# A change to a kernel

A Trainium2 kernel in Tile for eight cores. Each change is traced through the code before it is run; then its result is given, and at the end why.

## The inputs

From the reference program:

~~~python
D_MODEL = 2048
BATCH = 1
SEQ = 512
DEPTH = 1
HEAD_DIM = 128
SB_HEADS = 6
SB_WIDTH = SB_HEADS * HEAD_DIM
SC_GROUPS = 4
SC_WIDTH = SC_GROUPS * HEAD_DIM
GDN_HEADS = 6
GDN_WIDTH = GDN_HEADS * HEAD_DIM
D_MIX = SB_WIDTH + SC_WIDTH + GDN_WIDTH
SC_CONV = 3
GDN_CONV = 4
GDN_CHUNK = 64
SB_BLOCK = 128
D_FF = 4 * D_MODEL
RMS_EPS = 1e-6
L2_EPS = 1e-6
IN_DIM = 3 * SB_WIDTH + 3 * SC_WIDTH + 3 * GDN_WIDTH + GDN_WIDTH + 2 * GDN_HEADS
kernel_name = "hybrid_sb_conv_gdn_block"
_drawn_inputs = setup_float32
def setup_float32(seed: int = 0) -> dict:
    key = jax.random.key(0)
    ks = jax.random.split(key, 14)
    f32 = jnp.float32
    x = jax.random.normal(ks[0], (BATCH, SEQ, D_MODEL), f32)
    norm1_w = 1.0 + 0.02 * jax.random.normal(ks[1], (DEPTH, D_MODEL), f32)
    w_in = jax.random.normal(ks[2], (DEPTH, D_MODEL, IN_DIM), f32) * D_MODEL ** -0.5
    sc_conv_w = jax.random.normal(ks[3], (DEPTH, SC_CONV, SC_WIDTH), f32) * SC_CONV ** -0.5
    gdn_conv_w = jax.random.normal(ks[4], (DEPTH, GDN_CONV, 3 * GDN_WIDTH), f32) * GDN_CONV ** -0.5
    gdn_a_log = jnp.log(jax.random.uniform(ks[5], (DEPTH, GDN_HEADS), f32, 1.0, 16.0))
    dt = jnp.exp(jax.random.uniform(ks[6], (DEPTH, GDN_HEADS), f32, np.log(1e-3), np.log(1e-1)))
    gdn_dt_bias = dt + jnp.log(-jnp.expm1(-dt))
    gdn_norm_w = 1.0 + 0.02 * jax.random.normal(ks[7], (DEPTH, HEAD_DIM), f32)
    w_out = jax.random.normal(ks[8], (DEPTH, D_MIX, D_MODEL), f32) * D_MIX ** -0.5
    norm2_w = 1.0 + 0.02 * jax.random.normal(ks[9], (DEPTH, D_MODEL), f32)
    w_up = jax.random.normal(ks[10], (DEPTH, D_MODEL, D_FF), f32) * D_MODEL ** -0.5
    w_down = jax.random.normal(ks[11], (DEPTH, D_FF, D_MODEL), f32) * D_FF ** -0.5
    final_norm_w = 1.0 + 0.02 * jax.random.normal(ks[12], (D_MODEL,), f32)
    return {"x": x, "norm1_w": norm1_w, "w_in": w_in, "sc_conv_w": sc_conv_w,
            "gdn_conv_w": gdn_conv_w, "gdn_a_log": gdn_a_log, "gdn_dt_bias": gdn_dt_bias,
            "gdn_norm_w": gdn_norm_w, "w_out": w_out, "norm2_w": norm2_w, "w_up": w_up,
            "w_down": w_down, "final_norm_w": final_norm_w}
def setup_float32(seed=0):
    import zlib
    import numpy as np
    out = dict(_drawn_inputs(seed))
    spreads = {}
    factors = {'norm1_w': 2.745,
     'gdn_a_log': 3.216,
     'gdn_norm_w': 30.075,
     'norm2_w': 11.215,
     'final_norm_w': 8.488}
    for name, (base, spread) in spreads.items():
        noise = np.random.default_rng([zlib.crc32(name.encode()), seed]).standard_normal(out[name].shape)
        drawn = base * np.exp(spread * noise) if base else spread * noise
        out[name] = __import__('jax').numpy.asarray(drawn.astype(out[name].dtype))
    for name, factor in factors.items():
        out[name] = (out[name] * factor).astype(out[name].dtype)
    return out
def setup_inputs():
    return {k: jnp.asarray(v).astype(jnp.bfloat16) for k, v in setup_float32(0).items()}
~~~

## The kernel

This version passes the check below. Parts that the changes do not touch are left out, as marked.

~~~python
import numpy as np
import ml_dtypes
from concourse import mybir
import concourse.bass as bass
BF = mybir.dt.bfloat16
F32 = mybir.dt.float32
U16 = mybir.dt.uint16
ALU = mybir.AluOpType
ACT = mybir.ActivationFunctionType
GROUPS = [list(range(8))]
def input_shard_spec():
    ax = ("core_a", "core_b", "hbm")
    return {
        "w_out": (None, None, ax),
        "w_up": (None, None, ax),
        "w_down": (None, ax, None),
    }
def _consts():
    i = np.arange(128)
    r, c = i[:, None], i[None, :]
    mats = {}
    mats["ident"] = (r == c)
# ... lines 23 to 34 left out
def kernel(tc, ins, outs):
    E = mybir.EngineType
    with (
        tc.sbuf_pool(name="sb", bufs=1) as sb,
        tc.psum_pool(name="ps", bufs=8) as pp,
    ):
        with tc.manual_schedule(engines={E.SP, E.Pool, E.PE}):
            rest = _mixer(tc, ins, outs, sb, pp)
        with tc.manual_schedule(engines={E.PE, E.Activation, E.DVE, E.Pool, E.SP}):
            rest()
def _mixer(tc, ins, outs, sb, pp):
    nc = tc.nc
    why = "pid is in range(8), so the value is in range for every core"
    def within(v, lo, hi):
        return nc.s_assert_within(v, lo, hi, skip_runtime_bounds_check_because=why)
# ... lines 50 to 53 left out
    def psum(name, dt=F32):
        n = 512 if dt == F32 else 1024
        return pp.tile([128, n], dt, name=name, tag="ps")
    def bcast(dst, srct, **kw):
        with tc.collective(replica_groups=GROUPS, shared_outs=[dst], sems=1) as cc:
            inc = cc.remote_dma_broadcast_einops(dst, srct, remote_sem=cc.sems[0], **kw)
            cc.wait_inc(cc.sems[0], inc, acquire=[dst])
# ... lines 61 to 64 left out
    cm = sb.tile([128, nconst, 128], BF, name="cm")
    C = {n: cm[:, k, :] for k, n in enumerate(names)}
    ident = C["ident"]
    nc.sync.dma_start(out=cm[:, 0:3, :], in_=cview[:, 0:3, :])
    prow1 = sb.tile([16, 128], BF, name="prow1")
    xp = []
    for j in range(4):
        if j % 2 == 0:
            xt_ = sb.tile([128, 2, 4, 512], BF, name="x%d" % j, tag="A%d" % (j // 2))
        xp.append(xt_[:, j % 2])
    def load_x(j):
        nc.sync.dma_start(out=xp[j], in_=x[0, :, 512 * j:512 * j + 512].rearrange("(b p) c -> p b c", p=128))
    load_x(0)
    nc.sync.dma_start(out=prow1[:], in_=ins["norm1_w"][0, :].rearrange("(k p) -> k p", p=128))
    pid = nc.partition_id()
    isB = within(pid // 6, 0, 1)
# ... lines 81 to 84 left out
    wtok = sb.tile([128, 16, 130], BF, name="wtok", tag="wtok")
    wab = sb.tile([128, 16, 12], BF, name="wab")
    wt = [None] * 6
    for t in (1, 0, 4, 5, 2, 3):
        if t in (1, 4, 2):
            wpair = sb.tile([128, 2, 16, 128], BF, name="wp%d" % t, tag="wp%d" % {1: 0, 4: 1, 2: 2}[t])
        wt[t] = wpair[:, 0 if t in (1, 4, 2) else 1]
    def woff(t):
        return within(hh * 128 + offA[t] + isB * (offB[t] - 512 - offA[t]), 0, 6796)
    def load_w(dst, off, j, n=4):
        nc.sync.dma_start(out=dst[:, n * j:n * j + n, 0:128], in_=w_in[0, 128 * n * j:128 * n * (j + 1), bass.ds(off, 128)].rearrange("(k p) c -> p k c", p=128))
    tokoff = within(hh * 128 + 1536, 0, 6796)
    off1 = woff(1)
    load_w(wt[1], off1, 0)
    load_x(1)
    load_w(wtok, tokoff, 0)
    nc.sync.dma_start(out=wab[:], in_=w_in[0, :, 6912:6924].rearrange("(k p) c -> p k c", p=128))
    load_w(wt[1], off1, 1)
    load_x(2)
    load_w(wtok, tokoff, 1)
    load_w(wt[1], off1, 2)
    load_x(3)
    load_w(wtok, tokoff, 2)
    load_w(wt[1], off1, 3)
    load_w(wtok, tokoff, 3)
    for t in (0, 2, 4, 3, 5):
        off = woff(t)
        for j in range(2):
            load_w(wt[t], off, j, 8)
        if t == 0:
            nc.sync.dma_start(out=cm[:, 3:nconst, :], in_=cview[:, 3:nconst, :])
    xo = sb.tile([128, 4, 256], BF, name="xo")
    nc.sync.dma_start(out=xo[:], in_=x[0, :, bass.ds(pid * 256, 256)].rearrange("(b p) c -> p b c", p=128))
    wout = sb.tile([128, 16, 256], BF, name="wout")
    nc.sync.dma_start(out=wout[:], in_=ins["w_out"][0].rearrange("(k p) c -> p k c", p=128))
    fw8 = sb.tile([8, 256], BF, name="fw8")
    nc.sync.dma_start(out=fw8[:], in_=ins["final_norm_w"][:].rearrange("(c e) -> c e", e=256))
    wup = sb.tile([128, 16, 1024], BF, name="wup")
    for q in range(4):
        nc.sync.dma_start(out=wup[:, :, 256 * q:256 * q + 256], in_=ins["w_up"][0, :, 256 * q:256 * q + 256].rearrange("(k p) c -> p k c", p=128))
    hTt = [sb.tile([128, 8, 512], BF, name="hT%d" % u, tag="A%d" % (2 + u)) for u in range(2)]
    def hT(k):
        return hTt[k // 8][:, k % 8, :]
    NR = 12 + 6 + 1 + 2
    prow = sb.tile([NR, 128], BF, name="prow")
    gcw = ins["gdn_conv_w"]
    abp = sb.tile([128, 2], BF, name="abp")
    for t in (1, 0, 2):
        nc.gpsimd.dma_start(out=prow[4 * t:4 * t + 4, :], in_=gcw[0, :, bass.ds(hh * 128 + t * 768, 128)])
    nc.gpsimd.dma_start(out=abp[:, 0:1], in_=ins["gdn_a_log"][0:1, bass.ds(hh, 1)].to_broadcast((128, 1)))
    nc.gpsimd.dma_start(out=abp[:, 1:2], in_=ins["gdn_dt_bias"][0:1, bass.ds(hh, 1)].to_broadcast((128, 1)))
    for t in range(2):
        nc.gpsimd.dma_start(out=prow[12 + 3 * t:15 + 3 * t, :], in_=ins["sc_conv_w"][0, :, bass.ds(sg * 128 + t * 256, 128)])
    nc.gpsimd.dma_start(out=prow[18:19, :], in_=ins["gdn_norm_w"][:, :])
    nc.gpsimd.dma_start(out=prow[19:21, :], in_=ins["norm2_w"][0, bass.ds(pid * 256, 256)].rearrange("(k p) -> k p", p=128))
    def const_tile(shape, v, name, dt=F32, eng=nc.vector):
        t = sb.tile(shape, dt, name=name)
        eng.memset(t[:], v)
        return t
# ... lines 144 to 149 left out
    wz = sb.tile([128, 512], BF, name="wz", tag="h3")
    nc.vector.memset(wz[:], 0.0)
    c13 = const_tile([128, 128], 2.0 ** -13, "c13", BF)
    predi = sb.tile([128, 1], F32, name="predi")
    pm = sb.tile([128, 256], U16, name="pm")
    iot = sb.tile([128, 8], F32, name="iot")
# ... lines 156 to 160 left out
    for t in range(3):
        ut[t] = sb.tile([128, 515], BF, name="u%d" % t)
# ... lines 163 to 168 left out
    pc1 = sb.tile([128, 16], F32, name="pc1")
    nc.vector.tensor_copy(pc1[:], p1p[:, 0:16])
    st = sb.tile([128, 4, 4], F32, name="st")
    tps = []
    kps = []
    def stats(j):
        for tb in range(4):
            jq = sb.tile([128, 512], BF, name="jq", tag="f%d" % tb)
            if tb % 2 == 0:
                nc.scalar.activation(jq[:], xp[j][:, tb, :], ACT.Square, accum_out=st[:, tb, j:j + 1])
            else:
                nc.vector.scalar_tensor_tensor(jq[:], xp[j][:, tb, :], 1.0, xp[j][:, tb, :], ALU.mult, ALU.mult, accum_out=st[:, tb, j:j + 1])
    def xpose(j):
        for g in range(2):
            xtp = psum("xtp", BF)
            for kk in range(2):
                for tb in range(4):
                    nc.tensor.transpose(xtp[:, kk * 512 + tb * 128:kk * 512 + tb * 128 + 128], xp[j][:, tb, (2 * g + kk) * 128:(2 * g + kk + 1) * 128], ident)
            for kk in range(2):
                k = 4 * j + 2 * g + kk
                if kk == 0:
                    nc.vector.tensor_scalar(hT(k), xtp[:, kk * 512:(kk + 1) * 512], pc1[:, k:k + 1], None, ALU.mult)
                else:
                    nc.scalar.activation(hT(k), xtp[:, kk * 512:(kk + 1) * 512], ACT.Copy, scale=pc1[:, k:k + 1])
    def key(j):
        if j == 0:
            kps.append(psum("kps"))
        for k in range(4 * j, 4 * j + 4):
            nc.tensor.matmul(kps[0][:], wt[1][:, k, :], hT(k), start=(k == 0), stop=(k == 15))
    def tok(j):
        if j == 0:
            for i in range(2):
                nc.vector.tensor_copy(wtok[:, :, 128 + i:129 + i], wab[:, :, bass.ds(hh + 6 * i, 1)])
            tps.extend(psum("tps%d" % tb) for tb in range(4))
        for k in range(4 * j, 4 * j + 4):
            for tb in range(4):
                nc.tensor.matmul(tps[tb][:, 0:130], hT(k)[:, tb * 128:(tb + 1) * 128], wtok[:, k, :], start=(k == 0), stop=(k == 15))
    xpose(0)
    stats(0)
    key(0)
    xpose(1)
    stats(1)
    tok(0)
    key(1)
    xpose(2)
    stats(2)
    tok(1)
    key(2)
    stats(3)
    xpose(3)
    pcolp = psum("pcolp", BF)
    nc.tensor.transpose(pcolp[:, 0:NR], prow[:], ident[0:NR, 0:NR])
    pcol = sb.tile([128, NR], F32, name="pcol")
    nc.vector.tensor_copy(pcol[:], pcolp[:, 0:NR])
    tok(2)
    key(3)
    rsum = sb.tile([128, 4], F32, name="rsum")
    nc.vector.tensor_reduce(rsum[:], st[:], mybir.AxisListType.X, ALU.add)
    r1 = sb.tile([128, 4], F32, name="r1")
    nc.scalar.activation(r1[:], rsum[:], ACT.Ln, bias=e6[:], scale=1.0 / 2048)
    nc.scalar.activation(r1[:], r1[:], ACT.Exp, scale=-0.5)
    rhl = sb.tile([128, 2, 4], BF, name="rhl")
    nc.vector.tensor_copy(rhl[:, 0, :], r1[:])
    nc.vector.tensor_tensor(rhl[:, 1, :], r1[:], rhl[:, 0, :], ALU.subtract)
    rdg = []
    for u in range(2):
        rd = sb.tile([128, 4, 128], BF, name="rdg%d" % u, tag="h%d" % u)
        nc.vector.tensor_tensor(rd[:], ident.unsqueeze(1).to_broadcast((128, 4, 128)), rhl[:, u, :].unsqueeze(2).to_broadcast((128, 4, 128)), ALU.mult)
        rdg.append(rd)
    rbp = psum("rbp")
    for u in range(2):
        nc.tensor.matmul(rbp[:], ones[:], rdg[u][:].rearrange("p a b -> p (a b)"), start=(u == 0), stop=(u == 1))
    rbc = sb.tile([128, 512], F32, name="rbc")
    nc.scalar.copy(rbc[:], rbp[:])
    tok(3)
    diag = sb.tile([128, 12, 128], BF, name="diag")
    for k in (4, 5, 6, 7, 0, 1, 2, 3, 8, 9, 10, 11):
        eng = nc.vector if 4 <= k < 8 else nc.gpsimd
        eng.tensor_scalar(diag[:, k, :], ident, pcol[:, k:k + 1], None, ALU.mult)
    nea = sb.tile([128, 1], F32, name="nea")
    nc.scalar.activation(nea[:], abp[:, 0:1], ACT.Exp)
    dtb = sb.tile([128, 1], F32, name="dtb")
    nc.vector.tensor_copy(dtb[:], abp[:, 1:2])
    nc.vector.tensor_tensor(ut[1][:, 3:515], kps[0][:], rbc[:], ALU.mult)
    ab = sb.tile([128, 2, 4], F32, name="ab")
# ... lines 254 to 256 left out
    g1 = sb.tile([128, 4], F32, name="g1")
    nc.vector.tensor_scalar(g1[:], ab[:, 0, :], dtb[:, 0:1], 30.0, ALU.add, ALU.min)
    nc.scalar.activation(g1[:], g1[:], ACT.Exp)
    nc.scalar.activation(g1[:], g1[:], ACT.Ln, bias=one[:])
    gg = sb.tile([128, 4], F32, name="gg")
    nc.vector.scalar_tensor_tensor(gg[:], ab[:, 0, :], dtb[:, 0:1], g1[:], ALU.add, ALU.max)
    nc.vector.tensor_scalar(gg[:], gg[:], nea[:, 0:1], None, ALU.mult)
    ghl = sb.tile([128, 2, 4], BF, name="ghl")
    nc.vector.tensor_copy(ghl[:, 0, :], gg[:])
    nc.vector.tensor_tensor(ghl[:, 1, :], gg[:], ghl[:, 0, :], ALU.subtract)
    G = []
    for u in range(2):
        gt = sb.tile([128, 4, 128], BF, name="G%d" % u, tag="h%d" % u)
        nc.vector.tensor_tensor(
            gt[:], C["triu"].unsqueeze(1).to_broadcast((128, 4, 128)),
            ghl[:, u, :].unsqueeze(2).to_broadcast((128, 4, 128)), ALU.mult)
        G.append(gt)
    beta = sb.tile([128, 4], F32, name="beta")
    nc.scalar.activation(beta[:], ab[:, 1, :], ACT.Exp, scale=-1.0)
    sv = sb.tile([128, 4, 128], BF, name="sv")
    for tb in range(4):
        nc.scalar.activation(sv[:, tb, :], tps[tb][:, 0:128], ACT.Copy, scale=r1[:, tb:tb + 1])
    work = []
    def fill(n):
        for _ in range(min(n, len(work))):
            work.pop(0)()
    def queue_proj(t, done, h=None):
        box = []
        sl = slice(0, 512) if h is None else slice(h * 256, (h + 1) * 256)
        n = sl.stop - sl.start
        def mm(k):
            if k == 0:
                box.append(psum("proj%d" % t))
            nc.tensor.matmul(box[0][:, 0:n], wt[t][:, k, :], hT(k)[:, sl], start=(k == 0), stop=(k == 15))
            if k == 15:
                done(box[0], sl)
        for k in range(16):
            work.append(lambda k=k: mm(k))
    def conv(t):
        ps = psum("conv%d" % t)
        for i in range(4):
            nc.tensor.matmul(ps[:], diag[:, 4 * t + i, :], ut[t][:, i:i + 512], start=(i == 0), stop=(i == 3))
        return ps
    def sigmoid(src, name, n=512):
        e = sb.tile([128, n], F32, name=name, tag="acc")
        nc.scalar.activation(e[:], src, ACT.Exp, scale=-1.0)
        nc.vector.tensor_scalar(e[:], e[:], 1e30, None, ALU.min)
        nc.scalar.activation(e[:], e[:], ACT.Ln, bias=one[:])
        nc.scalar.activation(e[:], e[:], ACT.Exp, scale=-1.0)
        return e
    def silu(cp, dst, name):
        e = sigmoid(cp[:], "e" + name)
        nc.vector.tensor_tensor(dst, cp[:], e[:], ALU.mult)
    def evac_u(t):
        return lambda ps, sl: nc.vector.tensor_tensor(ut[t][:, 3:515], ps[:], rbc[:], ALU.mult)
    sq_ = sb.tile([128, 512], BF, name="sbq")
    sk_ = sb.tile([128, 512], BF, name="sbk")
    zraw = sb.tile([128, 512], BF, name="zraw")
    def evac_sq(ps, sl):
        nc.vector.scalar_tensor_tensor(sq_[:], ps[:], 128.0 ** -0.5, rbc[:], ALU.mult, ALU.mult)
    def evac_sk(ps, sl):
        nc.vector.tensor_tensor(sk_[:, sl], ps[:, 0:256], rbc[:, sl], ALU.mult)
        nc.vector.tensor_tensor(ysc[0][:, sl], accs[0][:, sl], sk_[:, sl], ALU.mult)
    def evac_z(ps, sl):
        nc.vector.tensor_tensor(zraw[:, sl], ps[:, 0:256], rbc[:, sl], ALU.mult)
        sz = sigmoid(zraw[:, sl], "ez", 256)
        nc.vector.scalar_tensor_tensor(zg[:, sl], zraw[:, sl], pcol[:, 18:19], sz[:], ALU.mult, ALU.mult)
        nc.vector.tensor_tensor(ysc[1][:, sl], accs[1][:, sl], zraw[:, sl], ALU.mult)
    ysc = [sb.tile([128, 512], BF, name="ysc%d" % j) for j in range(2)]
    accs = [None, None]
    zg = sb.tile([128, 512], BF, name="zg")
    queue_proj(0, evac_u(0))
    queue_proj(2, evac_u(2))
    queue_proj(4, evac_sq)
    fill(4)
    cp = conv(1)
    kT = sb.tile([128, 512], BF, name="kT")
    silu(cp, kT[:], "k")
    nc.vector.tensor_scalar(beta[:], beta[:], 1e30, 1.0, ALU.min, ALU.add)
    nc.vector.reciprocal(beta[:], beta[:])
    fill(7)
    dN = psum("dN")
    for c in range(4):
        for u in range(2):
            nc.tensor.matmul(dN[:, c * 128:(c + 1) * 128], G[u][:, c, :], C["sgt"], start=(u == 0), stop=(u == 1))
    Ds = sb.tile([128, 4, 128], BF, name="Ds", tag="h2")
# ... lines 343 to 350 left out
            nc.tensor.matmul(smp[:, 4 * n:4 * n + 4], m, ghl[:, u, :], start=(u == 0), stop=(u == 1))
    eg = sb.tile([128, 12], F32, name="eg")
    nc.scalar.activation(eg[:], smp[:, 0:12], ACT.Exp)
    fill(4)
    ksq = sb.tile([128, 512], BF, name="ksq", tag="ksq")
    nc.scalar.activation(ksq[:], kT[:], ACT.Square)
    kkp = psum("kkp")
# ... lines 358 to 362 left out
    ssk = sb.tile([128, 4], F32, name="ssk")
    nc.vector.tensor_scalar(ssk[:], ssp[:, 0:4], 1e-6, None, ALU.add)
    nrk2 = sb.tile([128, 4], F32, name="nrk2")
    nc.vector.reciprocal(nrk2[:], ssk[:])
    nc.vector.scalar_tensor_tensor(nrk2[:], nrk2[:], -1.0, beta[:], ALU.mult, ALU.mult)
    nM = sb.tile([128, 4, 128], BF, name="nM", tag="h3")
    for c in range(4):
        nc.vector.scalar_tensor_tensor(nM[:, c, :], kkp[:, c * 128:(c + 1) * 128], nrk2[:, c:c + 1], Ds[:, c, :], ALU.mult, ALU.mult)
    fill(4)
    DTi = sb.tile([128, 4, 128], BF, name="DTi")
    nc.scalar.activation(DTi[:].rearrange("p a b -> p (a b)"), dT[:], ACT.Exp)
    nc.gpsimd.tensor_tensor(DTi[:], DTi[:], C["triu"].unsqueeze(1).to_broadcast((128, 4, 128)), ALU.mult)
# ... lines 375 to 377 left out
    ebc = sb.tile([128, 512], BF, name="ebc")
    nc.scalar.activation(ebc[:], bcp[:], ACT.Exp)
    ktp = psum("ktp", BF)
    for c in range(4):
        nc.tensor.transpose(ktp[:, c * 128:(c + 1) * 128], kT[:, c * 128:(c + 1) * 128], ident)
    kbs = sb.tile([128, 4], F32, name="kbs")
    nkb = sb.tile([128, 4, 128], BF, name="nkb")
    kdc = sb.tile([128, 4, 128], BF, name="kdc")
    ktv = ktp[:, 0:512].rearrange("p (c d) -> p c d", c=4)
    fill(6)
    TT = [None, None]
    Tn = [None, None]
    qT = sb.tile([128, 512], BF, name="qT")
    qsq = sb.tile([128, 512], BF, name="qsq")
    qd = sb.tile([128, 512], BF, name="qd")
    AT = sb.tile([128, 4, 128], BF, name="AT")
    vT = sb.tile([128, 512], BF, name="vT", tag="ksq")
    vb = sb.tile([128, 4, 128], BF, name="vb")
    rk = sb.tile([128, 4], F32, name="rk")
    for s in (1, 2, 4, 8, 16, 32, 64):
        Rs = []
        for pr in range(2):
            rp = psum("rp")
            for c in range(2):
                sl = slice(c * 128, (c + 1) * 128)
                rhs = ident if s == 1 else TT[pr][:, c, :]
                nc.tensor.matmul(rp[:, sl], ident, ident, start=True, stop=False)
                nc.tensor.matmul(rp[:, sl], nM[:, 2 * pr + c, :], rhs, start=False, stop=True)
            R = sb.tile([128, 2, 128], BF, name="R_%d_%d" % (s, pr), tag="R%d" % pr, bufs=2)
            nc.vector.tensor_tensor(
                R[:], rp[:, 0:256].rearrange("p (c d) -> p c d", c=2),
                C["lv%d" % s].unsqueeze(1).to_broadcast((128, 2, 128)), ALU.mult)
            Rs.append(R)
            fill(1)
        if s == 1:
            nc.vector.tensor_tensor(kbs[:], nrk2[:], eg[:, 0:4], ALU.mult)
# ... lines 414 to 416 left out
        for pr in range(2):
            R = Rs[pr]
# ... lines 419 to 428 left out
            else:
                nt = sb.tile([128, 2, 128], BF, name="TT_%d_%d" % (s, pr), tag="TT%d" % pr, bufs=2)
                nc.scalar.copy(nt[:].rearrange("p a b -> p (a b)"), tp[:, 0:256])
                TT[pr] = nt
            if s < 64:
                nt2 = sb.tile([128, 2, 128], BF, name="T_%d_%d" % (s, pr), tag="T%d" % pr, bufs=2)
# ... lines 435 to 453 left out
        if s == 32:
            vtp = psum("vtp", BF)
            for c in range(4):
                nc.tensor.transpose(vtp[:, c * 128:(c + 1) * 128], vT[:, c * 128:(c + 1) * 128], ident)
            nc.vector.tensor_tensor(vb[:], vtp[:, 0:512].rearrange("p (c d) -> p c d", c=4), rk[:].unsqueeze(2).to_broadcast((128, 4, 128)), ALU.mult)
    fill(len(work))
    nWT = sb.tile([128, 4, 128], BF, name="nWT")
    for pr in range(2):
        wp = psum("wp")
        for c in range(2):
            nc.tensor.matmul(wp[:, c * 128:(c + 1) * 128], nkb[:, 2 * pr + c, :], TT[pr][:, c, :], start=True, stop=True)
        nc.scalar.copy(nWT[:, 2 * pr:2 * pr + 2, :].rearrange("p a b -> p (a b)"), wp[:, 0:256])
    def sc_acc(j, a0, a1):
        ch = sb.tile([128, 514], BF, name="ch%d" % j, tag="ch")
        nc.gpsimd.memset(ch[:, 0:2], 0.0)
        nc.gpsimd.tensor_tensor(ch[:, 2:514], a0, a1, ALU.mult)
        acc = sb.tile([128, 512], F32, name="acc%d" % j)
        tmp = sb.tile([128, 512], F32, name="tmp%d" % j, tag="tmp")
        scl = 128.0 ** 0.5 if j == 1 else 1.0
        nc.gpsimd.tensor_scalar(acc[:], ch[:, 0:512], pcol[:, 12 + 3 * j:13 + 3 * j], scl, ALU.mult, ALU.mult)
        for i in (1, 2):
            nc.gpsimd.tensor_scalar(tmp[:], ch[:, i:i + 512], pcol[:, 12 + 3 * j + i:13 + 3 * j + i], scl, ALU.mult, ALU.mult)
            nc.gpsimd.tensor_tensor(acc[:], acc[:], tmp[:], ALU.add)
        return acc
    accs[0] = sc_acc(0, ut[0][:, 3:515], ut[1][:, 3:515])
    accs[1] = sc_acc(1, sq_[:], ut[2][:, 3:515])
    for h in range(2):
        queue_proj(3, evac_z, h)
        queue_proj(5, evac_sk, h)
    BANKS = [(0, (0, 1)), (1, (0, 1)), (1, (2, 3))]
    zt, spt, wT = [], [], []
    def sb_z(bi):
        h, kbs_ = BANKS[bi]
        z = psum("z%d" % bi)
        zt.append(z)
        n = 0
        for i, kb in enumerate(kbs_):
            q0 = max(kb * 128, h * 256)
            w = (h + 1) * 256 - q0
            nc.tensor.matmul(z[:, n:n + w], sk_[:, kb * 128:(kb + 1) * 128], sq_[:, q0:q0 + w], start=(i == 0), stop=False, skip_group_check=True)
            if kb * 128 == q0:
                nc.tensor.matmul(z[:, n:n + 128], ident, C["mneg"], start=False, stop=False, skip_group_check=True)
            n += w
        t30 = sb.tile([128, 512], F32, name="t30_%d" % bi, tag=("e0", "e1", "acc")[bi])
        nc.vector.tensor_scalar(t30[:, 0:n], z[:, 0:n], 30.0, None, ALU.min)
        nc.scalar.activation(t30[:, 0:n], t30[:, 0:n], ACT.Exp)
        nc.scalar.activation(t30[:, 0:n], t30[:, 0:n], ACT.Ln, bias=one[:])
        sp_ = sb.tile([128, 512], BF, name="spt%d" % bi, tag="f%d" % bi)
        nc.vector.tensor_tensor(sp_[:, 0:n], z[:, 0:n], t30[:, 0:n], ALU.max)
        spt.append(sp_)
    def region(h, kb):
        bi = 0 if h == 0 else 1 + kb // 2
        q0 = max(kb * 128, h * 256)
        off = 0 if kb % 2 == 0 else 256
        return bi, off, q0, (h + 1) * 256 - q0
    def sb_sums(h):
        nk = 2 * h + 2
        for kb in range(nk):
            bi, off, q0, w = region(h, kb)
            for jb in range(kb, nk):
                bj, offj, qj, wj = region(h, jb)
                d = off + qj - q0
                nc.tensor.matmul(zt[bi][:, d:d + wj], C["ntri"] if jb == kb else nones[:], spt[bj][:, offj:offj + wj], start=False, stop=(jb == nk - 1), skip_group_check=True)
        for bi, (hb, kbs_) in enumerate(BANKS):
            if hb == h:
                n = 512 if kbs_ == (0, 1) and h == 1 else 384
                w_ = sb.tile([128, 512], BF, name="wT%d" % bi, tag="h%d" % bi)
                nc.scalar.activation(w_[:, 0:n], zt[bi][:, 0:n], ACT.Exp)
                wT.append(w_)
    ysend = [sb.tile([128, 2, 256], BF, name="ysend%d" % h) for h in range(2)]
    def sb_out(h):
        hsl = slice(h * 256, (h + 1) * 256)
        yp = psum("yp%d" % h)
        nk = 2 * h + 2
        for kb in range(nk):
            bi, off, q0, w = region(h, kb)
            nc.tensor.matmul(yp[:, 256 - w:256], sv[:, kb, :], wT[bi][:, off:off + w], start=(kb == 0), stop=(kb == nk - 1))
        nc.scalar.copy(ysend[h][:, 1, :], yp[:, 0:256])
        nc.vector.copy_predicated(ysend[h][:, 1, :], pm[:], ysc[0][:, hsl])
    st_ = {"S": None}
    def scan_a(c):
        pr, cc_ = c // 2, c % 2
        S = st_["S"]
        vnp = psum("vnp")
        st_["vnp"] = vnp
        nc.tensor.matmul(vnp[:, 0:128], TT[pr][:, cc_, :], vb[:, c, :], start=True, stop=(c == 0))
        if c > 0:
            nc.tensor.matmul(vnp[:, 0:128], nWT[:, c, :], S[:], start=False, stop=True)
        vn = sb.tile([128, 128], BF, name="vn%d" % c, tag="vn", bufs=2)
        nc.vector.tensor_copy(vn[:], vnp[:, 0:128])
        st_["vn"] = vn
    def scan_b(c):
        pr, cc_ = c // 2, c % 2
        S, vn, vnp = st_["S"], st_["vn"], st_["vnp"]
        if c < 3:
            nc.tensor.matmul(vnp[:, 128:256], kdc[:, c, :], vn[:], start=True, stop=True)
            Sn = sb.tile([128, 128], BF, name="S%d" % c, tag="S", bufs=2)
            if c == 0:
                nc.vector.tensor_copy(Sn[:], vnp[:, 128:256])
            else:
                nc.vector.scalar_tensor_tensor(Sn[:], S[:], eg[:, 8 + c:9 + c], vnp[:, 128:256], ALU.mult, ALU.add)
        if cc_ == 0:
            st_["op"] = psum("op")
        osl = st_["op"][:, cc_ * 128:(cc_ + 1) * 128]
        nc.tensor.matmul(osl, vn[:], AT[:, c, :], start=True, stop=(c == 0))
        if c > 0:
            nc.tensor.matmul(osl, S[:], qd[:, c * 128:(c + 1) * 128], start=False, stop=True)
        if c < 3:
            st_["S"] = Sn
    ozs = {}
    def norm_a(pr):
        hsl = slice(pr * 256, (pr + 1) * 256)
        op = st_["op"]
        osq = sb.tile([128, 256], BF, name="osq%d" % pr)
        nc.scalar.activation(osq[:], op[:, 0:256], ACT.Square)
        oz = sb.tile([128, 256], F32, name="oz%d" % pr, tag="oz%d" % pr)
        nc.vector.tensor_tensor(oz[:], op[:, 0:256], zg[:, hsl], ALU.mult)
        ozs[pr] = oz, osq
    def norm_b(pr):
        hsl = slice(pr * 256, (pr + 1) * 256)
        oz, osq = ozs[pr]
        mp = psum("mp")
        nc.tensor.matmul(mp[:, 0:256], c13[:], qsq[:, hsl], start=True, stop=False)
        nc.tensor.matmul(mp[:, 0:256], meanm[:], osq[:], start=False, stop=True)
        rr = sb.tile([128, 256], F32, name="rr%d" % pr, tag="rr%d" % pr)
        nc.scalar.activation(rr[:], mp[:, 0:256], ACT.Ln, bias=e10[:])
        nc.scalar.activation(rr[:], rr[:], ACT.Exp, scale=-0.5)
        nc.vector.tensor_tensor(ysend[pr][:, 0, :], oz[:], rr[:], ALU.mult)
        nc.vector.copy_predicated(ysend[pr][:, 0, :], pm[:], ysc[1][:, hsl])
    yT = []
    def send_y(h):
        yf = sb.tile([128, 8, 2, 256], BF, name="yT%d" % h, tag="yT%d" % h)
        bcast(yf[:], ysend[h][:], repeat="R p j t -> S p R j t")
        yT.append(yf)
    def dummy(n):
        d = psum("dummy")
        for _ in range(n):
            nc.tensor.matmul(d[:], ones[:], hTt[0][:, 0, :], start=True, stop=True)
    fill(4)
    scan_a(0)
    fill(6)
    scan_b(0)
    fill(6)
    scan_a(1)
    fill(8)
    scan_b(1)
    fill(8)
    sb_z(0)
    scan_a(2)
    norm_a(0)
    fill(12)
    scan_b(2)
    sb_sums(0)
    norm_b(0)
    fill(6)
    sb_out(0)
    fill(len(work))
    send_y(0)
    sb_z(1)
    sb_z(2)
    scan_a(3)
    scan_b(3)
    norm_a(1)
    norm_b(1)
    sb_sums(1)
    sb_out(1)
    send_y(1)
    dummy(8)
    def rest():
        x1T = []
        xr1 = []
        ops = {}
        for h in range(2):
            for m in range(2):
                ops[h, m] = psum("op%d%d" % (h, m))
        x1o = sb.tile([128, 4, 256], BF, name="x1o", tag="e0")
        for h in range(2):
            xs1 = sb.tile([128, 2, 256], BF, name="xs1_%d" % h)
            xr = sb.tile([128, 2, 256], BF, name="xr1_%d" % h, tag="f%d" % h)
            xr1.append(xr)
            for m in range(2):
                msl = slice(m * 128, (m + 1) * 128)
                ps = ops[h, m]
                for r in range(8):
                    for jj in range(2):
                        kb = r if jj == 1 else (10 + r if r < 6 else r + 2)
                        nc.tensor.matmul(ps[:, 0:256], wout[:, kb, msl], yT[h][:, r, jj, :], start=(r == 0 and jj == 0), stop=False)
                for b in range(2):
                    nc.tensor.matmul(ps[:, b * 128:(b + 1) * 128], xo[:, 2 * h + b, msl], ident, start=False, stop=(b == 1))
                nc.scalar.activation(xs1[:, m, :], ps[:, 0:256], ACT.Copy, scale=pcol[:, 19 + m:20 + m])
                nc.vector.tensor_copy(xr[:, m, :], ps[:, 0:256])
            xf = sb.tile([128, 8, 2, 256], BF, name="x1T%d" % h, tag="wp%d" % h)
            bcast(xf[:], xs1[:], repeat="R p j t -> S p R j t")
            x1T.append(xf)
        wdn = []
        for q in range(4):
            wd = sb.tile([128, 2, 2048], BF, name="wdn%d" % q, tag="A%d" % q)
            nc.sync.dma_start(out=wd[:], in_=ins["w_down"][0, 256 * q:256 * q + 256, :].rearrange("(k p) c -> p k c", p=128))
            wdn.append(wd)
        for h in range(2):
            xtp1 = psum("xtp1", BF)
            for b in range(2):
                for m in range(2):
                    nc.tensor.transpose(xtp1[:, b * 256 + m * 128:b * 256 + (m + 1) * 128], xr1[h][:, m, b * 128:(b + 1) * 128], ident)
            nc.vector.tensor_copy(x1o[:, 2 * h:2 * h + 2, :].rearrange("p a b -> p (a b)"), xtp1[:, 0:512])
        x1f = sb.tile([128, 4, 256], BF, name="x1f", tag="e1")
        bcast(x1f[:], x1o[:], rearrange="R (S a) t e -> S (a R) t e")
        fwp = psum("fwp")
        nc.tensor.matmul(fwp[:, 0:256], C["sel8"][0:8, :], fw8[:], start=True, stop=True)
        fw = sb.tile([128, 256], F32, name="fw")
        nc.scalar.copy(fw[:], fwp[:, 0:256])
        blk8f = sb.tile([128, 128], F32, name="blk8f")
        nc.vector.tensor_copy(blk8f[:], C["blk8"])
        act = [sb.tile([128, 8, 256], BF, name="act%d" % h) for h in range(2)]
        r2 = sb.tile([128, 4], F32, name="r2")
        s2 = sb.tile([128, 4], F32, name="s2")
        for h in range(2):
            for f in range(8):
                ps = psum("up")
                for k in range(16):
                    nc.tensor.matmul(ps[:, 0:256], wup[:, k, f * 128:(f + 1) * 128], x1T[h][:, k // 2, k % 2, :], start=(k == 0), stop=(k == 15))
                rl = sb.tile([128, 256], F32, name="rl", tag=("oz0", "oz1", "rr0")[f % 3])
                nc.scalar.activation(rl[:], ps[:, 0:256], ACT.Relu)
                nc.vector.tensor_tensor(act[h][:, f, :], rl[:], rl[:], ALU.mult)
                if h == 1 and f == 2:
                    for b in range(4):
                        jk = sb.tile([128, 256], BF, name="jk", tag="jk", bufs=2)
                        nc.scalar.activation(jk[:], x1f[:, b, :], ACT.Square, accum_out=s2[:, b:b + 1])
                if h == 1 and f == 4:
                    s2p = psum("s2p")
                    nc.tensor.matmul(s2p[:, 0:4], blk8f[:], s2[:], start=True, stop=True)
                    nc.vector.tensor_scalar(r2[:], s2p[:, 0:4], 1.0 / 2048, 1e-6, ALU.mult, ALU.add)
                    nc.vector.reciprocal(r2[:], r2[:])
        rcvs = {}
        def down(b):
            last = b == 3
            part = sb.tile([128, 2, 8, 128] if last else [128, 2048], BF, name="part%d" % b, tag=("wp2", "yT0")[b % 2])
            rcv = sb.tile([128, 2, 8, 128] if last else [128, 8, 256], BF, name="rcv%d" % b, tag=("yT1", "wp0")[b % 2])
            rcvs[b] = rcv
            for n in range(4):
                ps = psum("dn")
                for f in range(8):
                    wv = wdn[f // 2][:, f % 2, :]
                    if last:
                        mv = wv.rearrange("p (c u e) -> p c u e", c=8, u=2)[:, (n % 2) * 4:(n % 2) * 4 + 4, n // 2, :]
                    else:
                        mv = wv[:, n * 512:(n + 1) * 512]
                    nc.tensor.matmul(ps[:], act[b // 2][:, f, (b % 2) * 128:(b % 2) * 128 + 128], mv, start=(f == 0), stop=(f == 7))
                    if f == 7 and b > 0 and n == 1:
                        fin_a(b - 1)
                    if f == 3 and b > 0 and n == 3:
                        fin_b(b - 1)
                dst = part[:, n // 2, (n % 2) * 4:(n % 2) * 4 + 4, :].rearrange("p c e -> p (c e)") if last else part[:, n * 512:(n + 1) * 512]
                if n % 2 == 0:
                    nc.vector.tensor_copy(dst, ps[:])
                else:
                    nc.scalar.copy(dst, ps[:])
                if last and n % 2 == 1:
                    bcast(rcv[:, n // 2], part[:, n // 2], rearrange="R (S a) c e -> S (a c) R e")
            if b > 0:
                send_out(b - 1)
            if not last:
                bcast(rcv[:], part[:], rearrange="R (S a) (c e) -> S (a c) R e", sizes={"e": 256})
        fins = {}
        def fin_a(b):
            last = b == 3
            rcv = rcvs[b]
            x2 = sb.tile([128, 256], F32, name="x2", tag="x2", bufs=2)
            if last:
                fp = psum("fp")
                for u in range(2):
                    usl = slice(u * 128, (u + 1) * 128)
                    for r in range(8):
                        nc.tensor.matmul(fp[:, usl], ident, rcv[:, u, r, :], start=(r == 0), stop=(r == 7))
                    nc.vector.scalar_tensor_tensor(x2[:, usl], fp[:, usl], r2[:, b:b + 1], x1f[:, b, usl], ALU.mult, ALU.add)
            else:
                fs = sb.tile([128, 256], F32, name="fs", tag="rr1")
                nc.vector.tensor_reduce(fs[:], rcv[:].rearrange("p r e -> p e r"), mybir.AxisListType.X, ALU.add)
                nc.vector.scalar_tensor_tensor(x2[:], fs[:], r2[:, b:b + 1], x1f[:, b, :], ALU.mult, ALU.add)
            ss = sb.tile([128, 1], F32, name="ss", tag="ss", bufs=2)
            jk2 = sb.tile([128, 256], BF, name="jk2", tag="jk", bufs=2)
            nc.scalar.activation(jk2[:], x2[:], ACT.Square, accum_out=ss[:])
            fins[b] = x2, ss
        def fin_b(b):
            x2, ss = fins[b]
            fsp = psum("fsp")
            nc.tensor.matmul(fsp[:, 0:1], blk8f[:], ss[:], start=True, stop=True)
            rf = sb.tile([128, 1], F32, name="rf", tag="rf", bufs=2)
            nc.scalar.activation(rf[:], fsp[:, 0:1], ACT.Ln, bias=e6[:], scale=1.0 / 2048)
            nc.scalar.activation(rf[:], rf[:], ACT.Exp, scale=-0.5)
            of = sb.tile([128, 256], BF, name="of", tag="of", bufs=2)
            nc.vector.scalar_tensor_tensor(of[:], x2[:], rf[:, 0:1], fw[:], ALU.mult, ALU.mult)
            fins[b] = of
        def send_out(b):
            of = fins[b]
            oall = sb.tile([128, 8, 256], BF, name="oall%d" % b, tag=("oal", "wtok")[b % 2])
            bcast(oall[:], of[:], repeat="R p e -> S p R e")
            nc.sync.dma_start(
                out=out[0, b * 128:(b + 1) * 128, :].rearrange("t d -> (t d)").rearrange("(r p e) -> p r e", r=8, p=128),
                in_=oall[:])
# ... lines 754 to 756 left out
        fin_b(3)
        send_out(3)
    return rest
~~~

## The check

Each version is built for the chip and then run in the instruction-level simulator with its race detector on. The run must end, and the outputs must be finite and agree with the reference within bounds. A version can fail by a data race, a semaphore race, a deadlock, NaN or inf, wrong values, a read of memory that it has not written, or a refusal by the build. The simulator fills memory that was never written with NaN and refuses most reads of bytes that still belong to an earlier tile. Tile gives a tile its slot at its first write; tiles of one tag take their slots in the order in which the code first writes them, while other ready work may be reordered; a deadlock over slots is found when the kernel is built.

## Change 1, to the kernel above

~~~diff
--- before.py
+++ after.py
@@ -85,10 +85,10 @@
     wtok = sb.tile([128, 16, 130], BF, name="wtok", tag="wtok")
     wab = sb.tile([128, 16, 12], BF, name="wab")
     wt = [None] * 6
-    for t in (1, 0, 4, 5, 2, 3):
-        if t in (1, 4, 2):
-            wpair = sb.tile([128, 2, 16, 128], BF, name="wp%d" % t, tag="wp%d" % {1: 0, 4: 1, 2: 2}[t])
-        wt[t] = wpair[:, 0 if t in (1, 4, 2) else 1]
+    for t in (1, 0, 2, 4, 3, 5):
+        if t in (1, 2, 3):
+            wpair = sb.tile([128, 2, 16, 128], BF, name="wp%d" % t, tag="wp%d" % (t - 1))
+        wt[t] = wpair[:, 0 if t in (1, 2, 3) else 1]
     def woff(t):
         return within(hh * 128 + offA[t] + isB * (offB[t] - 512 - offA[t]), 0, 6796)
     def load_w(dst, off, j, n=4):
@@ -97,17 +97,17 @@
     off1 = woff(1)
     load_w(wt[1], off1, 0)
     load_x(1)
+    load_w(wt[1], off1, 1)
+    load_x(2)
+    load_w(wt[1], off1, 2)
     load_w(wtok, tokoff, 0)
     nc.sync.dma_start(out=wab[:], in_=w_in[0, :, 6912:6924].rearrange("(k p) c -> p k c", p=128))
-    load_w(wt[1], off1, 1)
-    load_x(2)
     load_w(wtok, tokoff, 1)
-    load_w(wt[1], off1, 2)
     load_x(3)
+    load_w(wt[1], off1, 3)
     load_w(wtok, tokoff, 2)
-    load_w(wt[1], off1, 3)
     load_w(wtok, tokoff, 3)
-    for t in (0, 2, 4, 3, 5):
+    for t in (0, 2, 4, 5, 3):
         off = woff(t)
         for j in range(2):
             load_w(wt[t], off, j, 8)
@@ -115,7 +115,7 @@
             nc.sync.dma_start(out=cm[:, 3:nconst, :], in_=cview[:, 3:nconst, :])
     xo = sb.tile([128, 4, 256], BF, name="xo")
     nc.sync.dma_start(out=xo[:], in_=x[0, :, bass.ds(pid * 256, 256)].rearrange("(b p) c -> p b c", p=128))
-    wout = sb.tile([128, 16, 256], BF, name="wout")
+    wout = sb.tile([128, 16, 256], BF, name="wout", tag="wout")
     nc.sync.dma_start(out=wout[:], in_=ins["w_out"][0].rearrange("(k p) c -> p k c", p=128))
     fw8 = sb.tile([8, 256], BF, name="fw8")
     nc.sync.dma_start(out=fw8[:], in_=ins["final_norm_w"][:].rearrange("(c e) -> c e", e=256))
@@ -208,12 +208,12 @@
     key(0)
     xpose(1)
     stats(1)
-    tok(0)
     key(1)
     xpose(2)
     stats(2)
+    key(2)
+    tok(0)
     tok(1)
-    key(2)
     stats(3)
     xpose(3)
     pcolp = psum("pcolp", BF)
@@ -221,6 +221,7 @@
     pcol = sb.tile([128, NR], F32, name="pcol")
     nc.vector.tensor_copy(pcol[:], pcolp[:, 0:NR])
     tok(2)
+    tok(3)
     key(3)
     rsum = sb.tile([128, 4], F32, name="rsum")
     nc.vector.tensor_reduce(rsum[:], st[:], mybir.AxisListType.X, ALU.add)
@@ -240,7 +241,6 @@
         nc.tensor.matmul(rbp[:], ones[:], rdg[u][:].rearrange("p a b -> p (a b)"), start=(u == 0), stop=(u == 1))
     rbc = sb.tile([128, 512], F32, name="rbc")
     nc.scalar.copy(rbc[:], rbp[:])
-    tok(3)
     diag = sb.tile([128, 12, 128], BF, name="diag")
     for k in (4, 5, 6, 7, 0, 1, 2, 3, 8, 9, 10, 11):
         eng = nc.vector if 4 <= k < 8 else nc.gpsimd
@@ -334,7 +334,7 @@
     silu(cp, kT[:], "k")
     nc.vector.tensor_scalar(beta[:], beta[:], 1e30, 1.0, ALU.min, ALU.add)
     nc.vector.reciprocal(beta[:], beta[:])
-    fill(7)
+    fill(6)
     dN = psum("dN")
     for c in range(4):
         for u in range(2):
@@ -351,7 +351,7 @@
             nc.tensor.matmul(smp[:, 4 * n:4 * n + 4], m, ghl[:, u, :], start=(u == 0), stop=(u == 1))
     eg = sb.tile([128, 12], F32, name="eg")
     nc.scalar.activation(eg[:], smp[:, 0:12], ACT.Exp)
-    fill(4)
+    fill(3)
     ksq = sb.tile([128, 512], BF, name="ksq", tag="ksq")
     nc.scalar.activation(ksq[:], kT[:], ACT.Square)
     kkp = psum("kkp")
@@ -368,7 +368,7 @@
     nM = sb.tile([128, 4, 128], BF, name="nM", tag="h3")
     for c in range(4):
         nc.vector.scalar_tensor_tensor(nM[:, c, :], kkp[:, c * 128:(c + 1) * 128], nrk2[:, c:c + 1], Ds[:, c, :], ALU.mult, ALU.mult)
-    fill(4)
+    fill(3)
     DTi = sb.tile([128, 4, 128], BF, name="DTi")
     nc.scalar.activation(DTi[:].rearrange("p a b -> p (a b)"), dT[:], ACT.Exp)
     nc.gpsimd.tensor_tensor(DTi[:], DTi[:], C["triu"].unsqueeze(1).to_broadcast((128, 4, 128)), ALU.mult)
@@ -384,7 +384,7 @@
     nkb = sb.tile([128, 4, 128], BF, name="nkb")
     kdc = sb.tile([128, 4, 128], BF, name="kdc")
     ktv = ktp[:, 0:512].rearrange("p (c d) -> p c d", c=4)
-    fill(6)
+    fill(4)
     TT = [None, None]
     Tn = [None, None]
     qT = sb.tile([128, 512], BF, name="qT")
@@ -478,8 +478,8 @@
     accs[0] = sc_acc(0, ut[0][:, 3:515], ut[1][:, 3:515])
     accs[1] = sc_acc(1, sq_[:], ut[2][:, 3:515])
     for h in range(2):
+        queue_proj(5, evac_sk, h)
         queue_proj(3, evac_z, h)
-        queue_proj(5, evac_sk, h)
     BANKS = [(0, (0, 1)), (1, (0, 1)), (1, (2, 3))]
     zt, spt, wT = [], [], []
     def sb_z(bi):
@@ -589,23 +589,45 @@
         d = psum("dummy")
         for _ in range(n):
             nc.tensor.matmul(d[:], ones[:], hTt[0][:, 0, :], start=True, stop=True)
+    wdn = []
+    for q in range(4):
+        wd = sb.tile([128, 2, 2048], BF, name="wdn%d" % q, tag=("A0", "A1", "wp0", "wp1")[q])
+        nc.sync.dma_start(out=wd[:], in_=ins["w_down"][0, 256 * q:256 * q + 256, :].rearrange("(k p) c -> p k c", p=128))
+        wdn.append(wd)
+    ops = {}
+    def out_proj(h, m):
+        msl = slice(m * 128, (m + 1) * 128)
+        ps = psum("op%d%d" % (h, m))
+        for r in range(8):
+            for jj in range(2):
+                kb = r if jj == 1 else (10 + r if r < 6 else r + 2)
+                nc.tensor.matmul(ps[:, 0:256], wout[:, kb, msl], yT[h][:, r, jj, :], start=(r == 0 and jj == 0), stop=False)
+        for b in range(2):
+            nc.tensor.matmul(ps[:, b * 128:(b + 1) * 128], xo[:, 2 * h + b, msl], ident, start=False, stop=(b == 1))
+        if m == 0:
+            xs1 = sb.tile([128, 2, 256], BF, name="xs1_%d" % h)
+            xr = sb.tile([128, 2, 256], BF, name="xr1_%d" % h, tag=("f0", "f1")[h])
+            ops[h] = xs1, xr
+        xs1, xr = ops[h]
+        nc.scalar.activation(xs1[:, m, :], ps[:, 0:256], ACT.Copy, scale=pcol[:, 19 + m:20 + m])
+        nc.vector.tensor_copy(xr[:, m, :], ps[:, 0:256])
     fill(4)
     scan_a(0)
     fill(6)
     scan_b(0)
     fill(6)
     scan_a(1)
-    fill(8)
+    fill(6)
+    sb_z(0)
     scan_b(1)
     fill(8)
-    sb_z(0)
     scan_a(2)
     norm_a(0)
-    fill(12)
+    fill(6)
+    sb_sums(0)
     scan_b(2)
-    sb_sums(0)
     norm_b(0)
-    fill(6)
+    fill(8)
     sb_out(0)
     fill(len(work))
     send_y(0)
@@ -616,45 +638,25 @@
     norm_a(1)
     norm_b(1)
     sb_sums(1)
+    out_proj(0, 0)
     sb_out(1)
     send_y(1)
-    dummy(8)
+    out_proj(0, 1)
     def rest():
         x1T = []
-        xr1 = []
-        ops = {}
-        for h in range(2):
-            for m in range(2):
-                ops[h, m] = psum("op%d%d" % (h, m))
         x1o = sb.tile([128, 4, 256], BF, name="x1o", tag="e0")
         for h in range(2):
-            xs1 = sb.tile([128, 2, 256], BF, name="xs1_%d" % h)
-            xr = sb.tile([128, 2, 256], BF, name="xr1_%d" % h, tag="f%d" % h)
-            xr1.append(xr)
-            for m in range(2):
-                msl = slice(m * 128, (m + 1) * 128)
-                ps = ops[h, m]
-                for r in range(8):
-                    for jj in range(2):
-                        kb = r if jj == 1 else (10 + r if r < 6 else r + 2)
-                        nc.tensor.matmul(ps[:, 0:256], wout[:, kb, msl], yT[h][:, r, jj, :], start=(r == 0 and jj == 0), stop=False)
-                for b in range(2):
-                    nc.tensor.matmul(ps[:, b * 128:(b + 1) * 128], xo[:, 2 * h + b, msl], ident, start=False, stop=(b == 1))
-                nc.scalar.activation(xs1[:, m, :], ps[:, 0:256], ACT.Copy, scale=pcol[:, 19 + m:20 + m])
-                nc.vector.tensor_copy(xr[:, m, :], ps[:, 0:256])
-            xf = sb.tile([128, 8, 2, 256], BF, name="x1T%d" % h, tag="wp%d" % h)
-            bcast(xf[:], xs1[:], repeat="R p j t -> S p R j t")
+            if h == 1:
+                out_proj(1, 0)
+                out_proj(1, 1)
+            xf = sb.tile([128, 8, 2, 256], BF, name="x1T%d" % h, tag="A%d" % (2 + h))
+            bcast(xf[:], ops[h][0][:], repeat="R p j t -> S p R j t")
             x1T.append(xf)
-        wdn = []
-        for q in range(4):
-            wd = sb.tile([128, 2, 2048], BF, name="wdn%d" % q, tag="A%d" % q)
-            nc.sync.dma_start(out=wd[:], in_=ins["w_down"][0, 256 * q:256 * q + 256, :].rearrange("(k p) c -> p k c", p=128))
-            wdn.append(wd)
         for h in range(2):
             xtp1 = psum("xtp1", BF)
             for b in range(2):
                 for m in range(2):
-                    nc.tensor.transpose(xtp1[:, b * 256 + m * 128:b * 256 + (m + 1) * 128], xr1[h][:, m, b * 128:(b + 1) * 128], ident)
+                    nc.tensor.transpose(xtp1[:, b * 256 + m * 128:b * 256 + (m + 1) * 128], ops[h][1][:, m, b * 128:(b + 1) * 128], ident)
             nc.vector.tensor_copy(x1o[:, 2 * h:2 * h + 2, :].rearrange("p a b -> p (a b)"), xtp1[:, 0:512])
         x1f = sb.tile([128, 4, 256], BF, name="x1f", tag="e1")
         bcast(x1f[:], x1o[:], rearrange="R (S a) t e -> S (a R) t e")
@@ -688,7 +690,7 @@
         def down(b):
             last = b == 3
             part = sb.tile([128, 2, 8, 128] if last else [128, 2048], BF, name="part%d" % b, tag=("wp2", "yT0")[b % 2])
-            rcv = sb.tile([128, 2, 8, 128] if last else [128, 8, 256], BF, name="rcv%d" % b, tag=("yT1", "wp0")[b % 2])
+            rcv = sb.tile([128, 2, 8, 128] if last else [128, 8, 256], BF, name="rcv%d" % b, tag=("yT1", "wout")[b % 2])
             rcvs[b] = rcv
             for n in range(4):
                 ps = psum("dn")
@@ -699,19 +701,19 @@
                     else:
                         mv = wv[:, n * 512:(n + 1) * 512]
                     nc.tensor.matmul(ps[:], act[b // 2][:, f, (b % 2) * 128:(b % 2) * 128 + 128], mv, start=(f == 0), stop=(f == 7))
-                    if f == 7 and b > 0 and n == 1:
+                    if f == 5 and b > 0 and n == 1:
                         fin_a(b - 1)
-                    if f == 3 and b > 0 and n == 3:
+                    if f == 3 and b > 0 and n == 2:
                         fin_b(b - 1)
                 dst = part[:, n // 2, (n % 2) * 4:(n % 2) * 4 + 4, :].rearrange("p c e -> p (c e)") if last else part[:, n * 512:(n + 1) * 512]
                 if n % 2 == 0:
                     nc.vector.tensor_copy(dst, ps[:])
                 else:
                     nc.scalar.copy(dst, ps[:])
+                if b > 0 and n == 2:
+                    send_out(b - 1)
                 if last and n % 2 == 1:
                     bcast(rcv[:, n // 2], part[:, n // 2], rearrange="R (S a) c e -> S (a c) R e")
-            if b > 0:
-                send_out(b - 1)
             if not last:
                 bcast(rcv[:], part[:], rearrange="R (S a) (c e) -> S (a c) R e", sizes={"e": 256})
         fins = {}
@@ -719,17 +721,18 @@
             last = b == 3
             rcv = rcvs[b]
             x2 = sb.tile([128, 256], F32, name="x2", tag="x2", bufs=2)
-            if last:
-                fp = psum("fp")
-                for u in range(2):
-                    usl = slice(u * 128, (u + 1) * 128)
+            fp = psum("fp")
+            for u in range(2):
+                usl = slice(u * 128, (u + 1) * 128)
+                if u == 0 or last:
                     for r in range(8):
-                        nc.tensor.matmul(fp[:, usl], ident, rcv[:, u, r, :], start=(r == 0), stop=(r == 7))
-                    nc.vector.scalar_tensor_tensor(x2[:, usl], fp[:, usl], r2[:, b:b + 1], x1f[:, b, usl], ALU.mult, ALU.add)
-            else:
-                fs = sb.tile([128, 256], F32, name="fs", tag="rr1")
-                nc.vector.tensor_reduce(fs[:], rcv[:].rearrange("p r e -> p e r"), mybir.AxisListType.X, ALU.add)
-                nc.vector.scalar_tensor_tensor(x2[:], fs[:], r2[:, b:b + 1], x1f[:, b, :], ALU.mult, ALU.add)
+                        nc.tensor.matmul(fp[:, usl], ident, rcv[:, u, r, :] if last else rcv[:, r, usl], start=(r == 0), stop=(r == 7))
+                    src = fp[:, usl]
+                else:
+                    fs = sb.tile([128, 128], F32, name="fs", tag="rr1")
+                    nc.vector.tensor_reduce(fs[:], rcv[:, :, usl].rearrange("p r e -> p e r"), mybir.AxisListType.X, ALU.add)
+                    src = fs[:]
+                nc.vector.scalar_tensor_tensor(x2[:, usl], src, r2[:, b:b + 1], x1f[:, b, usl], ALU.mult, ALU.add)
             ss = sb.tile([128, 1], F32, name="ss", tag="ss", bufs=2)
             jk2 = sb.tile([128, 256], BF, name="jk2", tag="jk", bufs=2)
             nc.scalar.activation(jk2[:], x2[:], ACT.Square, accum_out=ss[:])
~~~

### Trace

1. The hunks in order.
   - wt pairing: order 1,0,2,4,3,5 over tags wp0, wp1, wp2.
   - SP load order: `wt[1]` pieces earlier, `wtok` and `wab` later, last pair 5 then 3.
   - `wout` gets tag "wout".
   - Prologue: `tok(0)` moves after `key(2)`, `tok(3)` before `key(3)`.
   - Fill counts 7→6, 4→3, 4→3, 6→4.
   - Second queue order: `queue_proj(5, evac_sk, h)` now precedes `queue_proj(3, evac_z, h)`.
   - `wdn` loads move ahead of the scan, on tags A0, A1, wp0, wp1; `out_proj` is new.
   - Scan sequence: new fill counts, `sb_z(0)` and `sb_sums(0)` earlier; `dummy(8)` goes.
   - `rest`: x1T on A2/A3, out_proj(1, ·) called there.
   - `down`: rcv on "yT1"/"wout", fin_a, fin_b and send_out earlier.
   - `fin_a`: every b uses an `fp` bank, half by PE and half by DVE unless last.

2. Pairing. t=1 opens wp0 half 0, t=0 takes half 1; t=2 opens wp1, t=4 takes half 1; t=3 opens wp2, t=5 takes half 1. All six entries are set, and the loads visit 1, then 0,2,4,5,3. Each half is loaded before its projection. Closed by `wt[t] = wpair[:, 0 if t in (1, 2, 3) else 1]`.

3. Prologue. `key(j)` and `tok(j)` read hT(4j..4j+3), so `xpose(j)` must come first. The new order is xpose 0, key 0, xpose 1, key 1, xpose 2, key 2, tok 0, tok 1, xpose 3, tok 2, tok 3, key 3. Every use follows its transposes. The start flag is at k==0 and stop at k==15 in both chains, still met in rising k. The four `tps` banks open later than before, with one `kps` and the rotating `xtp`, so no more than the same banks are held. `wab` and all four `wtok` pieces are traced as loads before `tok(0)`. Nothing is found here.

4. First queue. Items queued: 16 each for t=0, 2, 4, in all 48. Printed fills before the level loop: 4+6+3+3+4 = 20 (formerly 25). So evac_u(0) at item 16 has been traced. The loop adds at least 2 per level, and lines 414-416, 419-428 and 435-453, which hold the conv(0) and conv(2) uses, are left out. With only the printed `fill(1)`, item 32 is reached in level 32. Whether hidden fills add more cannot be seen, so this stays open. `fill(len(work))` after the loop empties the queue whatever the count.

5. Second queue. From that drain on, all lines up to the scan are printed. Work is now: sk h=0 as items 1-16, z h=0 as items 17-32, sk h=1 as 33-48, z h=1 as 49-64. The `done` callback runs at k==15, so evac_sk(h=0) is traced at item 16 and evac_z(h=0) at item 32.

6. Fills counted by hand in the new sequence: `fill(4)` 4; scan_a(0); `fill(6)` 10; scan_b(0); `fill(6)` 16; scan_a(1); `fill(6)` 22; sb_z(0); scan_b(1); `fill(8)` 30; scan_a(2); norm_a(0). Does sb_z(0) have its keys? It reads `sk_[:, kb * 128:(kb + 1) * 128]` for kb 0 and 1, columns 0-255, written at item 16; 22 ≥ 16 holds.

7. Does norm_a(0) have its gate? It runs `nc.vector.tensor_tensor(oz[:], op[:, 0:256], zg[:, hsl], ALU.mult)` with hsl 0-255. The printed writer of those columns is evac_z: `nc.vector.scalar_tensor_tensor(zg[:, sl], zraw[:, sl], pcol[:, 18:19], sz[:], ALU.mult, ALU.mult)`, traced only at item 32. At norm_a(0) only 30 items have been popped: matmuls k=0..13 of the z projection, with k=14 and 15 left in `work`.

8. Checks of that count. scan_a, scan_b, sb_z and norm_a contain no fill, so none hides between. Could older items sit in front and change it? That would only delay z further, and `fill(len(work))` emptied the list anyway. The old code had z first, at item 16, and sk at item 32, with 4+6+6+8+8 = 32 before sb_z(0): exactly enough. The new order swaps which consumer needs 32, and one fill has dropped from 8 to 6, so the sum falls two short.

9. Could Tile's reordering of DVE repair it? Dependencies come from the traced order of accesses. A read traced before the write makes the later write wait on the read, not the reverse. No earlier traced write to `zg` exists in the printed code, so the read has no producer and the tile has not been given a slot by a write. The bytes were never written under that name.

10. Rest of the scan. `fill(6)` after norm_a(0) reaches 36, so ysc[1] columns 0-255 are traced before norm_b(0), and ysc[0] before sb_out(0). The second half is safe: `fill(len(work))` precedes sb_z(1) and norm_a(1).

11. wdn slots. A0/A1 held x, last read in xpose(3) and stats(3). wp0 held t=1,0 and wp1 t=2,4, all drained before. Each is 2·2048·2 = 8192 bytes, equal to 2·4·512·2 and 2·16·128·2. wp2, still read by z and sk, is not reused there. No conflict.

12. out_proj. out_proj(0,·) reads yT[0], appended in send_y(0); out_proj(1,·) is in `rest`, after send_y(1). xr1_0 takes f0 after sb_sums(0) read spt0; xr1_1 takes f1 after sb_sums(1). x1T on A2/A3 follows the last hT read, since `work` is empty and dummy is not called.

13. down and fin_a. rcv1 reuses wout after out_proj(1,1), and rcv3 follows fin_a(1) in down(2). In fin_a, `rcv[:, r, usl]` is [128,128] bf16 against ident, a legal PE read, and DVE reads one PSUM input. fin_b at n==2, f==3 precedes send_out after n==2. These close.

14. Weighing. The open point of step 4 rests on unseen lines. The finding of steps 6 to 9 is in printed lines and holds on every schedule: norm_a(0) reads zg columns 0-255 two work items before their writer is traced. The natural report is a read of memory never written, with NaN in oz as the alternative form. The forecast is failure on that read.

Verdict before the run: it reads memory that it has not written, or goes out of bounds (chance of passing: 4 in 100).

### Result

The version read memory that it had not written, or went out of bounds.

~~~text
concourse.bass_interp.WorkerFailure: Worker process crashed during simulation: 1 (exit code 1), 2 (exit code 1), 3 (exit code 1), 4 (exit code 1), 5 (exit code 1), 6 (exit code 1), 7 (exit code 1), 8 (exit code 1)
Worker 1 raised RuntimeError: Attempt to read data for sbuf tensor zg_491 (id: 78) accessed memory that's uninitialized
(The other workers' errors are in this exception's `raised`, and on stderr.)
~~~

## Trying a fix

Steps 7 and 8 found this fault. The tensor `zg_491` in worker 1's message is the `zg` that `norm_a(0)` reads after 30 of the 32 needed items. The repair must supply two more items before it; adding them after `scan_b(1)` keeps the early `sb_z(0)`.

~~~diff
--- before.py
+++ after.py
@@ -621,5 +621,5 @@
     sb_z(0)
     scan_b(1)
-    fill(8)
+    fill(10)
     scan_a(2)
     norm_a(0)
~~~

The fills become 4+6+6+6+10 = 32, so `evac_z` for half 0 is traced before `norm_a(0)`; `sb_z(0)` still stands at 22, past the 16 it needs. Later fills reach 38 and 46, and `fill(len(work))` drains the rest. The projection bank closes sooner, so bank pressure should not rise. The remaining risk is a fault in the moved weight slots, `out_proj` or `down` that the early stop hid. Chance of passing: 88 in 100.

The patched version passed the check.

The pass confirms that the counts now reach item 32 before `norm_a(0)`; it does not test each hunk alone, and the patched version was not run on a chip. The patch cures the fault and keeps the early `sb_z(0)`; it places the last two matmuls of that z projection, and the `evac_z` call that follows them, ahead of `scan_a(2)`, and brings the items popped by the next two fills forward by two. Restoring `fill(8)` in front of `sb_z(0)` would give the same sum, but was not run.

## Why change 1 failed

The deciding rule comes from the code and the message: an instruction reads what was traced before it, and the simulator refuses most reads of bytes that nothing has written, this read of `zg` among them. In the first kernel the z projection led the queue, and the fills before `norm_a(0)` made 32, so its gate, due at item 16, was long written. On a chip `oz` would be formed from leftover SBUF bytes, so the code shows that the output would be harmed (not run).

The trace in hindsight. Steps 6 and 7 decided it, and step 8's recount of the first kernel, 32 before `sb_z(0)`, holds. Step 4 rested on left-out lines: whether the first queue, with 20 printed fills before the level loop, feeds the hidden conv uses in time. The patched version keeps those fills and passed in the simulator, so that doubt is settled there. The same pass covers the schedule changes of steps 3 and 10 to 13 together; the trace named no second fault. Of the two forms that step 14 offered, the run showed the unwritten read, not NaN.

To carry over. When a change reorders the items of a work queue that is drained by counted fills, alters a fill count, or moves a consumer among the fills, add up the fills before each consumer again. The sum must reach the item that writes that consumer's operand.
